# A change to a kernel

A Trainium2 kernel in Tile. Each change is traced through the code before it is run; then its result is given, and at the end why.

## The inputs

From the reference program:

~~~python
D_MODEL = 1024
BATCH = 1
SEQ = 512
DEPTH = 1
HEAD_DIM = 64
RWKV_HEADS = 8
RWKV_WIDTH = RWKV_HEADS * HEAD_DIM
ATT_Q_HEADS = 8
ATT_KV_HEADS = 2
ATT_GROUP = ATT_Q_HEADS // ATT_KV_HEADS
ATT_WIDTH = ATT_Q_HEADS * HEAD_DIM
KV_WIDTH = ATT_KV_HEADS * HEAD_DIM
WINDOW = 128
BLOCK = 128
DECAY_LORA = 32
ICLR_LORA = 32
GATE_LORA = 96
D_FF = 2816
N_BRANCH = 2
RMS_EPS = 1e-6
GN_EPS = 64e-5
RWKV_COLS = 3 * RWKV_WIDTH + DECAY_LORA + ICLR_LORA + GATE_LORA
ATT_COLS = ATT_WIDTH + 2 * KV_WIDTH
GATE_COLS = N_BRANCH * D_MODEL
IN_COLS = RWKV_COLS + ATT_COLS + GATE_COLS
kernel_name = "rwkv7_swa_sink_macaron_hybrid"
_first_inputs = setup_inputs
_narrow_inputs = setup_inputs
~~~

## The kernel

This version passes the check below. Parts that the changes do not touch are left out, as marked.

~~~python
from contextlib import ExitStack, contextmanager
import concourse.bass as bass
import concourse.tile as tile
from concourse import mybir
from concourse._compat import with_exitstack
from concourse.masks import make_identity
F32 = mybir.dt.float32
F32R = mybir.dt.float32r
U8 = mybir.dt.uint8
AF = mybir.ActivationFunctionType
ALU = mybir.AluOpType
AX = mybir.AxisListType
P = 128
T = 512
RW = 512
D = 1024
KT = D // P
DFF = 2816
FT = DFF // P
GROUPS = ((0, 8), (8, 8), (16, 6))
PAIRS = (set(range(4, 22, 2)), set(range(0, 22, 2)))
SUMS = (1, 0, 1, 1)
HT = T // 2
EARLY = 8
ZQ = 1
BMUL = 1
SSQ = (0, 0, 1, 0, 1, 0, 1, 0)
FLUSH = {3: 0}
HD = 64
C = 64
NCH = T // C
NB = T // P
DECAY = 0.6065306597126334
RMS_EPS = 1e-6
GN_EPS = 64e-5
NEG = -1.0e30
PITCH = 4 * (16 * C + 16)
TINY = 1.0e-24
COL_R, COL_K, COL_V, COL_L = 0, 512, 1024, 1536
COL_Q, COL_AK, COL_AV, COL_GR, COL_GA = 1696, 2208, 2336, 2464, 3488
WU = 512
WB = {"a": (3, 3, 3), "b": (3, 3, 3)}
JOBS = ("k0 r0 v0 k1 r1 v1 K V q0 k2 r2 v2 q1 k3 r3 v3 q2 q3 "
        + " ".join([f"g{c}" for c in range(16)] + [f"b{c}" for c in range(8)])).split()
RATIO = 0.65
LUMP = 2560.0
XS = (1, 3, 5, 7)
LATE = 6
GEV = 1
AHEAD = 4
LOE = (1, 1, 0)
WSUM = 1200.0
HOP = 900.0
class InOrder:
    def __init__(self, tc, engine):
        self.tc, self.engine = tc, engine
    def __getattr__(self, name):
        f = getattr(self.engine, name)
        return lambda *a, **k: self.tc.keep_in_program_order(f(*a, **k))
class Counted:
    def __init__(self, pe):
        self.pe, self.clock = pe, 0.0
    def matmul(self, out, lhsT, rhs, **k):
        self.pe.matmul(out, lhsT=lhsT, rhs=rhs, **k)
        self.clock += 4 * max(_free(lhsT) / 2, _free(rhs)) / 2.4
    def transpose(self, out, in_, ident):
        self.pe.transpose(out, in_, ident)
        self.clock += 2 * _free(in_) / 2.4
def interleave(lanes, pe, dense):
# ... lines 70 to 78 left out
        before = pe.clock
# ... lines 80 to 88 left out
def _free(a):
    n = 1
    for d in a.shape[1:]:
        n *= d
    return n
# ... lines 94 to 105 left out
):
    nc = tc.nc
    v, s, g, pe, dma = nc.vector, nc.scalar, nc.gpsimd, nc.tensor, nc.sync
    ALLP = slice(0, P)
    const = ctx.enter_context(tc.tile_pool(name="const", bufs=1))
    big = ctx.enter_context(tc.tile_pool(name="big", bufs=1))
    wpool = ctx.enter_context(tc.tile_pool(name="wpool", bufs=4))
    gp = ctx.enter_context(tc.tile_pool(name="gp", bufs=1))
    dram = ctx.enter_context(tc.tile_pool(name="dram", bufs=1, space=bass.MemoryType.DRAM))
    cur = {}
    ps = ctx.enter_context(tc.tile_pool(name="ps", bufs=4, space=bass.MemoryType.PSUM))
    def debug(name, ap):
        if dbg is not None and name in dbg:
            dma.dma_start(out=dbg[name], in_=ap)
    BUFS = {"g": 10, "w": 10, "t": 4, "hl": 4, "sm": 2, "fs": 2, "pt": 2, "AR": 3, "UV": 2, "GT": 2, "X": 2, "Zq": 2, "GI": 2,
            "bv": 2, "qn": 2, "S": 3, "tb": 2, "gt": 1, "xt": 3, "th": 4, "tl": 4, "rq": 2, "rd": 2, "Z": 2, "YT": 2, "W": 2, "h": 16, "wx": 6, "mg": 16, "o": 2}
    def slot(tag="g", shape=(P, T), dtype=F32, name=None):
        pool = gp if tag in ("g", "t", "hl", "sm", "fs", "gt") else cur["x" if tag in ("xt", "th", "tl", "wx") else "p"]
        return pool.tile(list(shape), dtype, tag=tag, name=name or tag, bufs=BUFS.get(tag, 1))
    @contextmanager
    def phase(name, which="p"):
        with tc.tile_pool(name=name, bufs=1) as p_:
            cur[which] = p_
            yield
    def psmm(st="a"):
        return ps.tile([P, T], F32, tag="mm" + st, name="mm", bufs=1)
    def pssm(st="a"):
        return ps.tile([P, T], F32, tag="sm" + st, name="sm", bufs=3)
    def load_raw(src, nk, nc_, st):
        raw = wpool.tile([P, WU], F32, tag="wr" + st, name="wr", bufs=WB[st][0])
        dma.dma_start(out=raw[:, :nk * nc_].rearrange("p (k c) -> p k c", c=nc_), in_=src)
        return raw
    def split_w(raw, nk, nc_, st, e=None):
        n = nk * nc_
        nb = WB[st]
        hi = wpool.tile([P, WU], F32R, tag="wh" + st, name="wh", bufs=nb[1])
        lo = wpool.tile([P, WU], F32R, tag="wl" + st, name="wl", bufs=nb[2])
        s.copy(out=hi[:, :n], in_=raw[:, :n])
        (e or v).tensor_tensor(out=lo[:, :n], in0=raw[:, :n], in1=hi[:, :n].bitcast(F32), op=ALU.subtract)
        return (hi[:, :n].rearrange("p (k c) -> p k c", c=nc_),
                lo[:, :n].rearrange("p (k c) -> p k c", c=nc_))
    def load_cols(w, c0, ncols, k0=0, k1=KT, st="a", raws=None, e=None):
        r = []
        view = None if raws else w.rearrange("(k p) c -> p k c", p=P)
        step = WU // ncols
        for k in range(k0, k1, step):
            n = min(step, k1 - k)
            raw = raws.pop(0) if raws else load_raw(view[:, k:k + n, c0:c0 + ncols], n, ncols, st)
            hi, lo = split_w(raw, n, ncols, st, e)
            r += [(hi[:, i, :], lo[:, i, :]) for i in range(n)]
        return r
    def mm3(acc, lhs, rhs, first=True, last=True):
        n = len(lhs)
        for k in range(n):
            (ah, al), (bh, bl) = lhs[k], rhs[k]
            pe.matmul(acc, lhsT=ah, rhs=bh, start=(first and k == 0), stop=False)
            pe.matmul(acc, lhsT=ah, rhs=bl, start=False, stop=False)
            pe.matmul(acc, lhsT=al, rhs=bh, start=False, stop=(last and k == n - 1))
    def split(src, hi, lo):
        s.copy(out=hi, in_=src)
        v.tensor_tensor(out=lo, in0=src, in1=hi.bitcast(F32), op=ALU.subtract)
    ident = const.tile([P, P], F32, name="ident")
    make_identity(nc, ident)
    ones = const.tile([P, P], F32, name="ones")
    g.memset(ones, 1.0)
# ... lines 171 to 174 left out
    bones = const.tile([P, P], F32R, name="bones")
    g.tensor_copy(out=bones, in_=bones_)
    eps_rms = const.tile([P, 1], F32, name="eps_rms")
# ... lines 178 to 183 left out
    dma.dma_start(out=fn1[0:KT, :], in_=ffn1_norm[0].rearrange("(n p) -> n p", p=P))
    xtok = []
    first = {}
    def load_x(j):
        t_ = slot("xt", (P, NB, 2 * P))
        dma.dma_start(out=t_, in_=xv[:, :, j * 2 * P:(j + 1) * 2 * P])
        xtok.append(t_)
    def load_first(which, w, u, st):
        view = w.rearrange("(k p) c -> p k c", p=P)
        first.setdefault(which, []).append(load_raw(view[:, 4 * u:4 * u + 4, 0:P], 4, P, st))
# ... lines 194 to 203 left out
    fn1c = const.tile([P, KT], F32, name="fn1c")
    v.tensor_copy(out=fn1c, in_=vps[:, 0:KT])
    xT = [slot("g", name="xT") for k in range(KT)]
    x1d = dram.tile([D, T], F32, name="x1d")
    xh = [big.tile([P, T], F32R, name=f"xh{k}") for k in range(KT)]
    xl = [big.tile([P, T], F32R, name=f"xl{k}") for k in range(KT)]
    xhl = list(zip(xh, xl))
    rs = big.tile([P, T], F32, name="rs")
    def gain_split(k, src, gcol):
        a = s.activation(xh[k], src, AF.Copy, scale=gcol)
        return a, v.scalar_tensor_tensor(out=xl[k], in0=src, scalar=gcol, in1=xh[k].bitcast(F32),
                                         op0=ALU.mult, op1=ALU.subtract)
    ssq_acc = {}
    def ssq_add(k, src, e=None):
        sq = slot("t")
        s.activation(sq, src, AF.Square)
        if k == 0:
            ssq_acc["t"] = sq
        else:
            o = slot("t")
            e = e or (v if k in (1, 3, 5, 7) else g)
            e.tensor_tensor(out=o, in0=ssq_acc["t"], in1=sq, op=ALU.add)
            ssq_acc["t"] = o
    def newton(var, y0, o, tag="t", add=None):
        t_ = slot(tag)
        s.activation(t_, y0, AF.Square)
        if add is None:
            v.tensor_tensor(out=t_, in0=var, in1=t_, op=ALU.mult)
        else:
            v.scalar_tensor_tensor(out=t_, in0=var, scalar=add, in1=t_, op0=ALU.add, op1=ALU.mult)
        v.scalar_tensor_tensor(out=o, in0=t_, scalar=-3.0, in1=y0, op0=ALU.add, op1=ALU.mult)
    def rs_finish():
        p_ = pssm()
        pe.matmul(p_, lhsT=ones, rhs=ssq_acc["t"], start=True, stop=True)
        var = slot("t")
        s.activation(var, p_, AF.Identity, scale=1.0 / D, bias=eps_rms)
        y0 = slot("t")
        s.activation(y0, var, AF.Abs_reciprocal_sqrt)
        m_ = slot("t")
        newton(var, y0, m_)
        v.tensor_scalar(out=rs, in0=m_, scalar1=-0.5, scalar2=None, op0=ALU.mult)
# ... lines 245 to 247 left out
    def first_split(j):
        wgu[j] += load_cols(None, 0, P, 0, 4, st="ab"[j], raws=first["gu"[j]])
    def first_mm(k):
        for j in (0, 1):
            mm3(pgu[j], wgu[j][k:k + 1], xhl[k:k + 1], first=(k == 0), last=(k + 1 == KT))
    def keep(k, p_):
        if k in XS:
            s.copy(out=xT[k], in_=p_)
        else:
            v.tensor_copy(out=xT[k], in_=p_)
# ... lines 258 to 286 left out
        a_ = slot("xt", (P, 4, HT))
# ... lines 288 to 301 left out
    def flush(n=0):
        while len(late) > n:
            tb.append(block_sums(*late.pop(0)))
    def ffn_pair(ws, f):
        def b_(c):
            if c < 4:
                flush()
                return [(tb[j][0][:, c, :], tb[j][1][:, c, :]) for j in range(KT // 2)]
            k, t_ = {4: (0, 0), 5: (1, 0), 6: (1, 1)}[c]
            return [tuple(z[2 * j + k][:, t_ * HT:(t_ + 1) * HT] for z in (xh, xl)) for j in range(KT // 2)]
        raw = []
        for st, w in zip("ab", ws):
# ... lines 314 to 323 left out
            raw.append(q)
        def tt(e, o, a, b, op=ALU.add):
            e.tensor_tensor(out=o, in0=a, in1=b, op=op)
        def prod(which, c):
            o = pssm("ab"[cnt[0] % 2])
            cnt[0] += 1
            for j in (0, 1):
                mm3(o[:, j * HT:(j + 1) * HT], parts(which(j), j), b_(c))
            return o
        def parts(r, j):
            h_, l_ = split_w(r, KT // 2, P, "ab"[j])
            return [(h_[:, k, :], l_[:, k, :]) for k in range(KT // 2)]
        cnt = [0]
        E = [(v, g)[n] for n in SUMS]
        s1 = slot(s1tag[0], name="s1")
        p_ = prod(lambda j: raw[j][0, 0], 4)
        s.copy(out=s1, in_=p_)
        p_ = prod(lambda j: raw[j][0, 1], 5)
        x0 = slot("xt", (P, 2, T))
        tt(v, x0[:, 0], s1, p_)
        S = [slot("wx", (P, WU)) for _ in (0, 1)]
# ... lines 345 to 365 left out
    def ffn_h(wg, wu, f0, nf, pairs, ahead=None):
        hh = []
        def act(gate, up):
            sg = slot("t")
            sv = sg if len(gate.shape) == 2 else sg.rearrange("p (a c) -> p a c", a=2)
            v.tensor_tensor(out=sv, in0=gate, in1=rs if len(gate.shape) == 2 else rs.rearrange("p (a c) -> p a c", a=2),
                            op=ALU.mult)
            s.activation(sg, sg, AF.Silu)
            v.tensor_tensor(out=sv, in0=sv, in1=up, op=ALU.mult)
            h_ = slot("h", dtype=F32R)
            l_ = slot("h", dtype=F32R)
            split(sg, h_, l_)
            hh.append((h_, l_))
        for f in range(f0, f0 + nf):
# ... lines 380 to 391 left out
            if isinstance(pw[0], list):
                w, pw = pw, [pssm(), pssm("b")]
                for j in (0, 1):
                    mm3(pw[j], w[j], xhl)
# ... lines 396 to 400 left out
    for hi_, (f0, nf) in enumerate(GROUPS):
        hh = ffn_h(ffn1_w_gate[0], ffn1_w_up[0], f0, nf, PAIRS[0], [pgu, nextw] if hi_ == 0 else None)
        if hi_ == 0:
            later.close()
            cen = const.tile([P, HD], F32, name="cen")
            for h in (0, 1):
                v.tensor_scalar(out=cen[h * HD:(h + 1) * HD, :], in0=ident[h * HD:(h + 1) * HD, h * HD:(h + 1) * HD],
                                scalar1=-1.0 / HD, scalar2=None, op0=ALU.add)
            gmask = const.tile([P, 6, C], F32, name="gmask")
            g.memset(gmask, 1.0)
            for h in (0, 1):
                sl = gmask[h * HD:(h + 1) * HD]
                for a_, op_ in ((0, ALU.is_gt), (1, ALU.is_gt), (2, ALU.is_ge), (3, ALU.is_ge)):
                    g.affine_select(out=sl[:, a_, :], in_=sl[:, a_, :], compare_op=op_, fill=0.0,
                                    base=0, channel_multiplier=-1, pattern=[[1, C]])
            mcur = const.tile([P, P], F32, name="mcur")
            g.memset(mcur, 1.0)
            g.affine_select(out=mcur, in_=mcur, compare_op=ALU.is_ge, fill=0.0, base=0, channel_multiplier=-1,
                            pattern=[[1, P]])
            pprev = const.tile([P, P], U8, name="pprev")
            pf = slot("t")[:, 0:P]
            g.memset(pf, 1.0)
            g.affine_select(out=pf, in_=pf, compare_op=ALU.is_gt, fill=0.0, base=0, channel_multiplier=-1,
                            pattern=[[1, P]])
            v.tensor_copy(out=pprev, in_=pf)
            negs = const.tile([P, 1], F32, name="negs")
            g.memset(negs, NEG)
            smask = const.tile([P, NCH, C], F32, name="smask")
            g.memset(smask, 1.0)
            g.memset(smask[:, :, 0:1], 0.0)
            ctiny = const.tile([P, 1], F32, name="ctiny")
            g.memset(ctiny, -TINY)
            ctiny2 = const.tile([P, 1], F32, name="ctiny2")
            g.memset(ctiny2, TINY)
            eps_gn = const.tile([P, 1], F32, name="eps_gn")
            g.memset(eps_gn, GN_EPS)
            rows = {}
            vin = slot("vin", (P, P))
            g.memset(vin, 0.0)
            pos = 0
            def add_rows(name, ap, n):
                nonlocal pos
                g.dma_start(out=vin[pos:pos + n, 0:ap.shape[-1]], in_=ap)
                rows[name] = pos
                pos += n
# ... lines 446 to 449 left out
            g.dma_start(out=vin[pos:pos + 1, :].rearrange("p (a b c) -> p a b c", a=2, b=2),
                        in_=rwkv_mu[:, 1536:1600].rearrange("p (a c) -> p a c", a=2).unsqueeze(2).broadcast_to([1, 2, 2, 32]))
            pos += 1
            for nm, ap in (("w0", rwkv_w0), ("a0", rwkv_a0), ("k_k", rwkv_k_k), ("k_a", rwkv_k_a),
                           ("ln_w", rwkv_ln_w), ("ln_b", rwkv_ln_b)):
                add_rows(nm, ap[0].rearrange("(n p) -> n p", p=P), 4)
            add_rows("r_k", rwkv_r_k[0].rearrange("(n h) d -> n (h d)", h=2), 4)
# ... lines 457 to 461 left out
            NV = pos
            vps = pssm()
            pe.transpose(vps[:, 0:P], vin, ident)
            vec = const.tile([P, NV], F32, name="vec")
            v.tensor_copy(out=vec, in_=vps[:, 0:NV])
            def col(name, i=0):
                return vec[:, rows[name] + i:rows[name] + i + 1]
            mu0 = rows["mu"]
            omu = const.tile([P, 15], F32, name="omu")
            v.tensor_scalar(out=omu, in0=vec[:, mu0:mu0 + 15], scalar1=-1.0, scalar2=1.0, op0=ALU.mult, op1=ALU.add)
            hkk = const.tile([P, 4], F32, name="hkk")
            v.tensor_scalar(out=hkk, in0=vec[:, rows["k_k"]:rows["k_k"] + 4], scalar1=0.5, scalar2=None, op0=ALU.mult)
            omka = const.tile([P, 4], F32, name="omka")
            v.tensor_scalar(out=omka, in0=vec[:, rows["k_a"]:rows["k_a"] + 4], scalar1=-1.0, scalar2=1.0,
                            op0=ALU.mult, op1=ALU.add)
            hlnw = const.tile([P, 4], F32, name="hlnw")
            v.tensor_scalar(out=hlnw, in0=vec[:, rows["ln_w"]:rows["ln_w"] + 4], scalar1=-0.5, scalar2=None, op0=ALU.mult)
            qkg = const.tile([P, 2], F32, name="qkg")
            v.tensor_tensor(out=qkg[:, 0:1], in0=col("qn"), in1=col("kn"), op=ALU.mult)
            v.tensor_scalar(out=qkg[:, 1:2], in0=qkg[:, 0:1], scalar1=-0.5 * HD ** -0.5, scalar2=None, op0=ALU.mult)
            sink = const.tile([P, 8], F32, name="sink")
            g.dma_start(out=sink, in_=attn_sinks.partition_broadcast(P) if len(attn_sinks.shape) == 1
                        else attn_sinks[0].partition_broadcast(P))
        for k in range(KT):
# ... lines 486 to 488 left out
            v.tensor_tensor(out=t_, in0=pd, in1=rsh, op=ALU.mult)
            v.tensor_tensor(out=xT[k], in0=xT[k], in1=t_, op=ALU.add)
            if hi_ == len(GROUPS) - 1:
                gain_split(k, xT[k], col("mix_norm", k))
                ssq_add(k, xT[k])
                dma.dma_start(out=x1d[k * P:(k + 1) * P, :], in_=xT[k])
# ... lines 495 to 499 left out
    def evac_shift(p_, mi, o, n=P):
        pt = slot("pt", (P, T + 4))
        g.memset(pt[:, 0:1], 0.0)
        v.tensor_tensor(out=pt[:n, 1:T + 1], in0=p_[:n], in1=rs[:n], op=ALU.mult)
        s.activation(o[:n], pt[:n, 1:T + 1], AF.Copy, scale=omu[:n, mi:mi + 1])
        v.scalar_tensor_tensor(out=o[:n], in0=pt[:n, 0:T], scalar=vec[:n, mu0 + mi:mu0 + mi + 1],
                               in1=o[:n], op0=ALU.mult, op1=ALU.add)
        return o
# ... lines 508 to 524 left out
    lod = dram.tile([3, RW, T], F32, name="lod")
    raw = load_raw(win.rearrange("(k p) c -> p k c", p=P)[:, :, COL_L:COL_L + HD], KT, HD, "a")
    lw = []
    for u in (0, 1):
        hi, lo = (wpool.tile([P, WU], F32R, tag=t_, name=t_, bufs=WB["a"][1]) for t_ in ("wha", "wla"))
# ... lines 530 to 538 left out
    p1 = pssm("b")
# ... lines 540 to 547 left out
    s.copy(out=la, in_=l0)
    for r_ in (slice(32, 64), slice(96, P)):
        v.tensor_tensor(out=la[r_], in0=l0[r_], in1=la[r_].bitcast(F32), op=ALU.subtract)
    gd = dram.tile([2 * D, T], F32, name="gd")
    COLS = {"k": COL_K, "r": COL_R, "v": COL_V, "q": COL_Q, "K": COL_AK, "V": COL_AV, "g": COL_GR, "b": 0}
    SHIFT = {"k": 4, "r": 0, "v": 8}
# ... lines 554 to 582 left out
    def next_job():
        for n, what in enumerate(jobs):
            c, i = what[0], int(what[1:] or 0)
            if c == "b" and not yas or c in SHIFT and i > begun["p"] + 1 or c == "q" and i > begun["a"] + 1:
                continue
            return jobs.pop(n)
        return None
# ... lines 590 to 621 left out
    def load_yas():
        for i in range(4):
            o = slot("t")
            dma.dma_start(out=o, in_=yd_[(4 + i) * P:(5 + i) * P, :])
            h_, l_ = (slot("w", dtype=F32R, name="yas") for _ in (0, 1))
            split(o, h_, l_)
            yas.append((h_, l_))
    jobs = list(JOBS)
    sp = Counted(pe)
    dense = dense_stream()
    def need(*whats):
        while not all(w_ in done for w_ in whats):
            yield 300.0
    for i in range(4):
        cs = slice(i * P, (i + 1) * P)
        for kind in range(3):
            pz = pssm()
            if kind == 2:
                mm3(pz, [(wg_h[0:96, cs], wg_l[0:96, cs])], [(lg[0][0:96], lg[1][0:96])])
            else:
                r0 = HD * kind
                pe.matmul(pz, lhsT=wa_h[r0:r0 + HD, cs], rhs=la[r0:r0 + HD], start=True, stop=False)
                pe.matmul(pz, lhsT=wa_l[r0:r0 + 32, cs], rhs=la[r0:r0 + 32], start=False, stop=True)
            if kind < 2:
                next(dense)
            o = slot("g")
            if kind == 2:
                s.copy(out=o, in_=pz)
            else:
                gate = s.activation(o, pz, AF.Sigmoid, bias=col(("w0", "a0")[kind], i))
            dma.dma_start(out=lod[kind, cs, :], in_=o)
    with tc.issue_after(gate.ins):
# ... lines 654 to 656 left out
    gis = [dram.tile([2 * NCH * PITCH], F32, name="gi", bufs=2) for _ in (0, 1)]
    for a in gis:
        a = a[:].rearrange("(p c) -> p c", p=P)
        dma.dma_start(out=a[:, 0:T], in_=zero)
        dma.dma_start(out=a[:, T:], in_=zero[:, 0:a.shape[1] - T])
    def head_sums(x_, sx="a"):
        hi = slot("t", dtype=F32R, name="hi")
        s.copy(out=hi, in_=x_)
        lo = slot("t", dtype=F32R, name="lo")
        v.tensor_tensor(out=lo, in0=x_, in1=hi.bitcast(F32), op=ALU.subtract)
        yield WSUM
        o = pssm(sx)
        pe.matmul(o, lhsT=bones, rhs=hi, start=True, stop=False)
        pe.matmul(o, lhsT=bones, rhs=lo, start=False, stop=True)
        sp.clock += 430.0
        return o
    def rsqrt(o, x_, add=0.0):
        s.activation(o, x_, AF.Ln, bias=add)
        s.activation(o, o, AF.Exp, scale=-0.5)
    def lod_load(kind, i):
        o = slot("g")
        dma.dma_start(out=o, in_=lod[kind, i * P:(i + 1) * P, :])
        return o
    yd_ = dram.tile([D, T], F32, name="yd_")
    def prep(i):
        begun["p"] = max(begun["p"], i)
        yield from need(*(c + str(i) for c in "krv"))
        km, rm, vm = (done.pop(c + str(i)) for c in "krv")
        sg = lod_load(0, i)
        av = lod_load(1, i)
        AR = slot("AR", (P, NCH, 2, C))
        c3 = lambda ap: ap.rearrange("p (n c) -> p n c", c=C)
        sc = slot("g")
        v.tensor_tensor_scan(out=sc, data0=smask.rearrange("p n c -> p (n c)"), data1=sg, initial=0.0,
                             op0=ALU.mult, op1=ALU.add)
        eM = slot("hl", (P, NCH))
        s.activation(eM, c3(sc)[:, :, 31], AF.Exp, scale=-DECAY)
        dc = slot("g")
        v.tensor_tensor(out=c3(dc), in0=c3(sc), in1=c3(sc)[:, :, 31:32].broadcast_to([P, NCH, C]),
                        op=ALU.subtract)
        v.tensor_tensor(out=sg, in0=dc, in1=sg, op=ALU.subtract)
        yield 1500.0
        E1, E2, E3 = sg, sc, dc
        s.activation(E1, sg, AF.Exp, scale=-DECAY)
        s.activation(E2, dc, AF.Exp, scale=-DECAY)
        s.activation(E3, dc, AF.Exp, scale=DECAY)
        q = slot("hl", (P, NCH), name="qn")
        v.tensor_tensor(out=q[:, 0:NCH - 1], in0=eM[:, 1:NCH], in1=c3(E2)[:, 0:NCH - 1, C - 1], op=ALU.mult)
        yield 500.0
        sq = slot("t")
        s.activation(sq, km, AF.Square, scale=col("k_k", i))
        pss = yield from head_sums(sq)
        yield 500.0
        var = slot("t")
        s.activation(var, pss, AF.Relu, bias=ctiny)
        y0 = slot("t")
        rsqrt(y0, var, ctiny2)
        m_ = slot("t")
        newton(var, y0, m_, add=TINY)
        yield 3000.0
        nkk = slot("t")
        v.scalar_tensor_tensor(out=nkk, in0=km, scalar=hkk[:, i:i + 1], in1=m_, op0=ALU.mult, op1=ALU.mult)
        v.tensor_tensor(out=AR[:, :, 0, :], in0=c3(nkk), in1=c3(E1), op=ALU.mult)
        yield 1000.0
        BK = slot("BK", (P, NCH, 2, C))
        HS = (slice(0, HD), slice(HD, P))
        v.scalar_tensor_tensor(out=nkk, in0=nkk, scalar=-1.0, in1=av, op0=ALU.mult, op1=ALU.mult)
        for h in (0, 1):
            v.tensor_tensor(out=BK[HS[h], :, h, :], in0=c3(nkk)[HS[h]], in1=c3(E3)[HS[h]], op=ALU.mult)
        yield 1200.0
        s.activation(av, av, AF.Identity, scale=col("k_a", i), bias=omka[:, i:i + 1])
        v.tensor_tensor(out=km, in0=km, in1=av, op=ALU.mult)
        for h in (0, 1):
            v.tensor_tensor(out=BK[HS[h], :, 1 - h, :], in0=c3(km)[HS[h]], in1=c3(E3)[HS[h]], op=ALU.mult)
        yield 1200.0
        v.tensor_tensor(out=AR[:, :, 1, :], in0=c3(rm), in1=c3(E2), op=ALU.mult)
        yield 1000.0
        while i > 1 and i - 2 not in ended:
            yield 300.0
        GT = slot("GT", (P, NCH // 2, 2, 6, C))
        for n in range(NCH // 2):
            for h in (0, 1):
                pg = pssm()[:, 0:6 * C].rearrange("p (a c) -> p a c", c=C)
                for m in (0, 1):
                    sp.matmul(pg[:, m:4:2, :], lhsT=BK[HS[h], 2 * n + m, :, :],
                              rhs=AR[HS[h], 2 * n + m, :, :], start=True, stop=True)
                sp.transpose(pg[:, 4:6, :], BK[:, 2 * n + h, :, :].rearrange("p a c -> p (a c)"), ident)
                v.tensor_tensor(out=GT[:, n, h, :, :], in0=pg, in1=gmask, op=ALU.mult)
                yield 0.0
        pvv = pssm()
        for n in range(NCH):
            ns = slice(n * C, (n + 1) * C)
            sp.matmul(pvv[HD:P, ns], lhsT=vm[0:HD, ns], rhs=cen[0:HD, :], start=True, stop=True)
            sp.matmul(pvv[0:HD, ns], lhsT=vm[HD:P, ns], rhs=cen[HD:P, :], start=True, stop=True)
        UV = slot("UV", (P, NCH, 2, C))
        s.copy(out=UV[HD:P, :, 0, :], in_=c3(pvv)[HD:P])
        v.tensor_copy(out=UV[0:HD, :, 1, :], in_=c3(pvv)[0:HD])
        st[i] = dict(AR=AR, GT=GT, UV=UV, q=q)
        yield 500.0
        v.scalar_tensor_tensor(out=rm, in0=rm, scalar=col("r_k", i), in1=km, op0=ALU.mult, op1=ALU.mult)
        pb = yield from head_sums(rm)
        bv = slot("bv")
        v.tensor_tensor(out=bv, in0=pb, in1=vm, op=ALU.mult)
        st[i]["bv"] = bv
        yield 0.0
    def blocks(t, b, i, j):
        base = t[:, i * b:(i + 1) * b, j * b:(j + 1) * b]
        ap = [list(q_) for q_ in base.ap]
        return bass.AP(tensor=base.tensor, offset=base.offset, ap=[ap[0], [2 * b * 17, 8 // b], ap[1], ap[2]])
    def bmm(o, a_, b_, pr, n, b, r=None):
        r = r or b
        np_ = o.shape[0]
        pv_ = pr[0:np_, 0:n * r * b * b].rearrange("p (m s c u) -> p m s c u", m=n, s=r, c=b)
        sh = [np_, r, b, b]
        for m in range(n):
            v.tensor_tensor(out=pv_[:, m], in0=a_[:, m].unsqueeze(2).broadcast_to(sh),
                            in1=b_[:, m].rearrange("p u c -> p c u").unsqueeze(1).broadcast_to(sh), op=ALU.mult)
        v.tensor_reduce(out=o, in_=pv_, axis=AX.X, op=ALU.add)
    def solve(i, st):
        GT = st["GT"]
        GI = slot("GI", (P, NCH, C))
        U = slot("U", (HD, 16, 16))
        Y = slot("Y", (HD, 16, 16))
        Yf = Y.rearrange("p s u -> p (s u)")
        Uf = U.rearrange("p s u -> p (s u)")
        g.memset(Y, 0.0)
        g.memset(Yf[:, 0:256:17], 1.0)
        tm = dram.tile([2 * NCH * PITCH], F32, name="tm", bufs=2)
        yd = dram.tile([HD, 256], F32, name="yd", bufs=2)
        gi = gis[i % 2]
        def mats(a, h):
            return a[h * NCH * PITCH:(h + 1) * NCH * PITCH].rearrange("(n z) -> n z", z=PITCH)[:, 0:C * C].rearrange(
                "n (s c) -> s n c", c=C)
        def diag(a, b, n, off):
            a = a[:].rearrange("(m z) -> m z", z=PITCH * b // C)[0:n]
            ap = [list(q_) for q_ in a.ap]
            return bass.AP(tensor=a.tensor, offset=a.offset + off, ap=[ap[0], [C, 16], [1, 16]])
        for h in (0, 1):
            for m in (0, 1):
                dma.dma_start(out=mats(tm, h)[:, m:NCH:2, :], in_=GT[h * HD:(h + 1) * HD, :, h, m, :])
        dma.dma_start(out=U, in_=diag(tm, 16, HD, 0))
        U1 = slot("U1", (P, 1, 16, 16))
        for r in range(4):
            dma.dma_start(out=U1[r * 32:r * 32 + 32, 0], in_=diag(tm, 32, 32, 16))
        yield 4500.0
        v.tensor_copy(out=Yf[:, 1:256:34], in_=Uf[:, 1:256:34])
        for b in (2, 4, 8):
            pr = slot("pr", (P, 512))
            V = slot("V", (HD, 64))[:, 0:8 * b].rearrange("p (m s c) -> p m s c", s=b, c=b)
            bmm(V, blocks(Y, b, 0, 0), blocks(U, b, 0, 1), pr, 8 // b, b)
            bmm(blocks(Y, b, 0, 1), V, blocks(Y, b, 1, 1), pr, 8 // b, b)
            yield 1500.0
        dma.dma_start(out=yd, in_=Yf)
        Y0, Y1 = slot("Y0", (P, 1, 4, 16)), slot("Y1", (P, 1, 16, 16))
        ydv = yd.rearrange("(m o) e -> m o e", o=2)
        for r in range(4):
            dma.dma_start(out=Y0[r * 32:r * 32 + 32].rearrange("p a s c -> p (a s c)"), in_=ydv[:, 0, r * 64:r * 64 + 64])
            dma.dma_start(out=Y1[r * 32:r * 32 + 32].rearrange("p a s c -> p (a s c)"), in_=ydv[:, 1, :])
        dma.dma_start(out=diag(gi, 16, HD, 0), in_=Y)
        yield 4500.0
        pr = slot("pr", (P, 512))
        W, X = slot("W", (P, 1, 4, 16)), slot("W", (P, 1, 4, 16))
        for o, a_, b_ in ((W, Y0, U1), (X, W, Y1)):
            for r in (0, 2):
                bmm(o[:, 0, r:r + 2], a_[:, :, r:r + 2], b_, pr, 1, 16, 2)
            yield 2000.0
        for r in range(4):
            a = diag(gi, 32, 32, 16)
            dma.dma_start(out=a[:, r * 4:r * 4 + 4, :], in_=X[r * 32:r * 32 + 32, 0])
        for h in (0, 1):
            dma.dma_start(out=GI[h * HD:(h + 1) * HD], in_=mats(gi, h))
        yield 4500.0
        st["GI"] = GI
    def wkv(i, sx):
        while st[i] is None or "GI" not in st[i]:
            yield 300.0
        AR, GT, UV, GI, q = (st[i][n_] for n_ in ("AR", "GT", "UV", "GI", "q"))
        HS = (slice(0, HD), slice(HD, P))
        OS = (slice(HD, P), slice(0, HD))
        Y1T = slot("YT", (P, 256))
        Y1Tv = Y1T.rearrange("p (n c) -> p n c", c=32)
        v.transpose(Y1Tv[0:32], GI[0:32, :, 0:32])
        v.transpose(Y1Tv[64:96], GI[64:96, :, 0:32])
        yield 1800.0
        p1 = pssm(sx)
        for n in range(NCH):
            for h in (0, 1):
                r0 = h * HD
                sp.matmul(p1[r0 + 32:r0 + HD, n * 32:(n + 1) * 32], lhsT=GT[r0:r0 + 32, n // 2, h, n % 2, 32:],
                          rhs=Y1Tv[r0:r0 + 32, n, :], start=True, stop=True)
        P1 = slot("YT", (P, 256))
        for r0 in (32, 96):
            s.copy(out=P1[r0:r0 + 32], in_=p1[r0:r0 + 32, 0:256])
        yield 1000.0
        p2 = pssm(sx)
        for n in range(NCH):
            for h in (0, 1):
                r0 = h * HD
                sp.matmul(p2[r0:r0 + 32, n * 32:(n + 1) * 32], lhsT=P1[r0 + 32:r0 + HD, n * 32:(n + 1) * 32],
                          rhs=GI[r0 + 32:r0 + HD, n, 32:64], start=True, stop=True)
        p2v = p2[:, 0:256].rearrange("p (n c) -> p n c", c=32)
        v.tensor_copy(out=GI[0:32, :, 32:64], in_=p2v[0:32])
        s.copy(out=GI[64:96, :, 32:64], in_=p2v[64:96])
        for h in (0, 1):
            g.tensor_copy(out=GT[HS[h], :, h, 0:2, :], in_=AR[HS[h], :, 0, :].rearrange("p (n m) c -> p n m c", m=2))
        ysb = slot("o")
        yield 1000.0
        for n in range(NCH):
            ns = slice(n * C, (n + 1) * C)
            last = n == NCH - 1
            pc = pssm(sx)
            px, pu, pz, py, pr_ = (pc[:, j * C:(j + 1) * C] for j in range(5))
            for h in (0, 1):
                ks_ = slice(0, P) if n else OS[h]
                sp.matmul(px[HS[h]], lhsT=GT[ks_, n // 2, h, n % 2, :], rhs=UV[ks_, n, h, :], start=True, stop=True)
            X = slot("X", (P, C))
            s.copy(out=X, in_=px)
            if n > 0 and not last:
                Zq = slot("Zq", (P, C))
                for h in (0, 1):
                    if ZQ:
                        s.activation(Zq[HS[h]], UV[HS[h], n, h, :], AF.Copy, scale=q[HS[h], n:n + 1])
                    else:
                        g.tensor_scalar(out=Zq[HS[h]], in0=UV[HS[h], n, h, :], scalar1=q[HS[h], n:n + 1], scalar2=None,
                                        op0=ALU.mult)
            yield HOP
            if n > 0:
                for h in (0, 1):
                    sp.matmul(pr_[HS[h]], lhsT=UV[HS[h], n, h, :], rhs=AR[HS[h], n, 1, :], start=True, stop=True)
            for h in (0, 1):
                sp.matmul(pu[HS[h]], lhsT=GI[HS[h], n, :], rhs=X[HS[h]], start=True, stop=True)
            v.tensor_copy(out=UV[HS[0], n, 0, :], in_=pu[HS[0]])
            s.copy(out=UV[HS[1], n, 1, :], in_=pu[HS[1]])
            if n > 0:
                s.copy(out=ysb[:, ns], in_=pr_)
            yield HOP
            if not last:
                for h in (0, 1):
                    sp.matmul(pz[HS[h]], lhsT=GT[:, n // 2, n % 2, 4 + h, :], rhs=UV[:, n, h, :], start=True, stop=True)
                for h in (0, 1):
                    if n == 0:
                        v.tensor_scalar(out=UV[HS[h], 1, h, :], in0=pz[HS[h]], scalar1=q[HS[h], 0:1], scalar2=None,
                                        op0=ALU.mult)
                    else:
                        v.scalar_tensor_tensor(out=UV[HS[h], n + 1, h, :], in0=pz[HS[h]], scalar=q[HS[h], n:n + 1],
                                               in1=Zq[HS[h]], op0=ALU.mult, op1=ALU.add)
            for h in (0, 1):
                sp.matmul(py[HS[h]], lhsT=UV[:, n, h, :], rhs=GT[:, n // 2, h, 2 + n % 2, :], start=True, stop=True)
            if n == 0:
                s.copy(out=ysb[:, ns], in_=py)
            else:
                v.tensor_tensor(out=ysb[:, ns], in0=py, in1=ysb[:, ns], op=ALU.add)
            yield HOP
        ended.append(i)
        gl = slot("pt", (P, T + 4), name="gl")[:, 0:T]
        dma.dma_start(out=gl, in_=lod[2, i * P:(i + 1) * P, :])
        sq = slot("t")
        s.activation(sq, ysb, AF.Square)
        yield 800.0
        pv_ = yield from head_sums(sq, sx)
        var = slot("t")
        s.activation(var, pv_, AF.Identity, scale=1.0 / HD, bias=eps_gn)
        y0 = slot("t")
        rsqrt(y0, var)
        m_ = slot("t")
        newton(var, y0, m_)
        yield 4000.0
        v.tensor_tensor(out=ysb, in0=ysb, in1=m_, op=ALU.mult)
        v.tensor_scalar(out=ysb, in0=ysb, scalar1=hlnw[:, i:i + 1], scalar2=col("ln_b", i),
                        op0=ALU.mult, op1=ALU.add)
        v.tensor_tensor(out=ysb, in0=ysb, in1=st[i]["bv"], op=ALU.add)
        v.tensor_tensor(out=ysb, in0=ysb, in1=gl, op=ALU.mult)
        debug(f"yr{i}", ysb)
        if i < 3:
            dma.dma_start(out=yd_[i * P:(i + 1) * P, :], in_=ysb)
        ys[i] = ysb
        yield 0.0
    def qk_norm(x_, gcol, o):
        sq = slot("w", name="tb")
        s.activation(sq, x_, AF.Square)
        yield 1000.0
        pss = yield from head_sums(sq, "b")
        yield 500.0
        var = slot("w", name="tb")
        s.activation(var, pss, AF.Identity, scale=1.0 / HD, bias=eps_rms)
        y0 = slot("w", name="tb")
        rsqrt(y0, var)
        newton(var, y0, y0, "w")
        v.scalar_tensor_tensor(out=o, in0=x_, scalar=gcol, in1=y0, op0=ALU.mult, op1=ALU.mult)
    def att_kv():
        yield from need("K", "V")
        kn, vT = done.pop("K"), done.pop("V")
        yield from qk_norm(kn, qkg[:, 1:2], kn)
        ks = slot("w", name="ks")
        for h in (0, 1):
            dma.dma_start(out=ks[h * HD:(h + 1) * HD, :], in_=kn[(1 - h) * HD:(2 - h) * HD, :])
        pvt = pssm("b")
        for b in range(NB):
            sp.transpose(pvt[:, b * P:(b + 1) * P], vT[:, b * P:(b + 1) * P], ident)
        vtok = slot("w", name="vtok")
        s.copy(out=vtok, in_=pvt)
        vdif = slot("vdif")
        s.copy(out=vdif[:, 0:P], in_=pvt[:, 0:P])
        v.tensor_tensor(out=vdif[:, P:], in0=pvt[:, P:], in1=vtok[:, 0:3 * P], op=ALU.subtract)
        kvs.append(((kn, ks), *(a.rearrange("p (b c) -> p b c", c=P) for a in (vtok, vdif))))
        yield 5000.0
    def att_q(i):
        begun["a"] = i
        yield from need(f"q{i}")
        qr = done.pop(f"q{i}")
        sq = slot("w", name="tb")
        s.activation(sq, qr, AF.Square)
        yield 1000.0
        pq = pssm("b")[:, 0:2 * NB].rearrange("p (b h) -> p b h", h=2)
        for b in range(NB):
            sp.matmul(pq[:, b, :], lhsT=sq[:, b * P:(b + 1) * P], rhs=bones.bitcast(F32)[:, 0:P:HD], start=True, stop=True)
        rq = slot("rq", (P, 4, NB, 2))
        var, y0, t0, o = (rq[:, j] for j in range(4))
        v.tensor_tensor(out=var, in0=pq, in1=rsc[:, 1, :].unsqueeze(2).broadcast_to([P, NB, 2]), op=ALU.mult)
        v.tensor_scalar(out=var, in0=var, scalar1=RMS_EPS, scalar2=None, op0=ALU.add)
        rsqrt(y0, var)
        v.tensor_tensor(out=t0, in0=y0, in1=y0, op=ALU.mult)
        v.tensor_tensor(out=t0, in0=t0, in1=var, op=ALU.mult)
        v.tensor_scalar(out=t0, in0=t0, scalar1=-0.5, scalar2=1.5, op0=ALU.mult, op1=ALU.add)
        v.tensor_tensor(out=o, in0=t0, in1=y0, op=ALU.mult)
        v.tensor_tensor(out=o, in0=o, in1=rsc[:, 0, :].unsqueeze(2).broadcast_to([P, NB, 2]), op=ALU.mult)
        qs_.append((qr, o))
        yield 1500.0
    def att(i):
        yield from att_q(i)
        (qn, rq), (kd, vtv, vdv) = qs_[i], kvs[0]
        kv = i // 2
        po = pssm("b")
        for h in (0, 1):
            hq = 2 * i + h
            hs = slice(h * HD, (h + 1) * HD)
            S = slot("w", name="S")
            Sv = S.rearrange("p (b c) -> p b c", c=P)
            for b2 in (0, 1):
                pS = pssm("b")
                pSv = pS.rearrange("p (b a c) -> p b a c", b=2, a=2)
                for bb in (0, 1):
                    b = 2 * b2 + bb
                    qs = qn[hs, b * P:(b + 1) * P]
                    if b == 0:
                        sp.matmul(pSv[:, 0, 1, :], lhsT=qs, rhs=kd[(kv + h) % 2][hs, 0:P], start=True, stop=True)
                    else:
                        sp.matmul(pSv[:, bb, :, :], lhsT=qs, rhs=kd[(kv + h) % 2][hs, (b - 1) * P:(b + 1) * P],
# ... lines 1005 to 1042 left out
        s.copy(out=o, in_=po)
        dma.dma_start(out=yd_[(4 + i) * P:(5 + i) * P, :], in_=o)
# ... lines 1045 to 1048 left out
    def lane_p(j):
        for i in (j, j + 2):
            while i > 1 and st[i - 1] is None:
                yield 300.0
            yield from prep(i)
            yield from solve(i, st[i])
    def lane_w(j):
        for i in (j, j + 2):
            yield from wkv(i, "ab"[j])
    def lane_a():
        yield from att_kv()
        for i in range(4):
            yield from att(i)
        yield 3000.0
        load_yas()
        yield 3000.0
# ... lines 1065 to 1122 left out
    fs = const.tile([P, NB, 8], F32, name="fs")
    ov = out[0].rearrange("(b p) d -> p b d", p=P)
    for hi_, (f0, nf) in enumerate(GROUPS):
        hh = ffn_h(ffn2_w_gate[0], ffn2_w_up[0], f0, nf, PAIRS[1])
        if hi_ == 0:
# ... lines 1128 to 1130 left out
            rcol = const.tile([P, NB], F32, name="rcol")
# ... lines 1132 to 1145 left out
            def down(f, b):
                bs = slice(b * P, (b + 1) * P)
                mm3(pds[b], [(a[:, bs], c[:, bs]) for a, c in hh[f:f + 1]], wd[f:f + 1],
                    first=(f == 0), last=(f + 1 == nf))
# ... lines 1150 to 1177 left out
_INS = ["x", "ffn1_norm", "ffn1_w_gate", "ffn1_w_up", "ffn1_w_down", "mix_norm", "w_in", "rwkv_mu", "rwkv_w0",
# ... lines 1179 to 1181 left out
_OUTS = [((1, 512, 1024), "float32")]
def kernel(**inputs):
# ... lines 1184 to 1190 left out
    for name in _INS:
        a = _np.ascontiguousarray(inputs[name])
        arrays[f"in_{name}_dram"] = a
        args.append(nc.dram_tensor(f"in_{name}_dram", a.shape, _mybir.dt.from_np(a.dtype), kind="ExternalInput").ap())
    for i, (shape, dtype) in enumerate(_OUTS):
        dt = _mybir.dt.from_np(_np.dtype(dtype))
        args.append(nc.dram_tensor(f"out_{i}_dram", shape, dt, kind="ExternalOutput").ap())
# ... lines 1198 to 1203 left out
~~~

## The check

Each version is built for the chip and then run in the instruction-level simulator with its race detector on. The run must end, and the outputs must be finite and agree with the reference within bounds. A version can fail by a data race, a semaphore race, a deadlock, NaN or inf, wrong values, a read of memory that it has not written, or a refusal by the build. The simulator fills memory that was never written with NaN and refuses most reads of bytes that still belong to an earlier tile. Tile gives a tile its slot at its first write; tiles of one tag take their slots in the order in which the code first writes them, while other ready work may be reordered; a deadlock over slots is found when the kernel is built.

## Change 1, to the kernel above

~~~diff
--- before.py
+++ after.py
@@ -117,7 +117,7 @@
     def debug(name, ap):
         if dbg is not None and name in dbg:
             dma.dma_start(out=dbg[name], in_=ap)
-    BUFS = {"g": 10, "w": 10, "t": 4, "hl": 4, "sm": 2, "fs": 2, "pt": 2, "AR": 3, "UV": 2, "GT": 2, "X": 2, "Zq": 2, "GI": 2,
+    BUFS = {"g": 10, "w": 8, "t": 4, "hl": 6, "sm": 2, "fs": 2, "pt": 2, "AR": 2, "UV": 2, "GT": 2, "X": 2, "Zq": 2, "GI": 2,
             "bv": 2, "qn": 2, "S": 3, "tb": 2, "gt": 1, "xt": 3, "th": 4, "tl": 4, "rq": 2, "rd": 2, "Z": 2, "YT": 2, "W": 2, "h": 16, "wx": 6, "mg": 16, "o": 2}
     def slot(tag="g", shape=(P, T), dtype=F32, name=None):
         pool = gp if tag in ("g", "t", "hl", "sm", "fs", "gt") else cur["x" if tag in ("xt", "th", "tl", "wx") else "p"]
@@ -406,11 +406,11 @@
             for h in (0, 1):
                 v.tensor_scalar(out=cen[h * HD:(h + 1) * HD, :], in0=ident[h * HD:(h + 1) * HD, h * HD:(h + 1) * HD],
                                 scalar1=-1.0 / HD, scalar2=None, op0=ALU.add)
-            gmask = const.tile([P, 6, C], F32, name="gmask")
+            gmask = const.tile([P, 3, C], F32, name="gmask")
             g.memset(gmask, 1.0)
             for h in (0, 1):
                 sl = gmask[h * HD:(h + 1) * HD]
-                for a_, op_ in ((0, ALU.is_gt), (1, ALU.is_gt), (2, ALU.is_ge), (3, ALU.is_ge)):
+                for a_, op_ in ((1, ALU.is_ge), (2, ALU.is_gt)):
                     g.affine_select(out=sl[:, a_, :], in_=sl[:, a_, :], compare_op=op_, fill=0.0,
                                     base=0, channel_multiplier=-1, pattern=[[1, C]])
             mcur = const.tile([P, P], F32, name="mcur")
@@ -716,7 +716,7 @@
         yield 3000.0
         nkk = slot("t")
         v.scalar_tensor_tensor(out=nkk, in0=km, scalar=hkk[:, i:i + 1], in1=m_, op0=ALU.mult, op1=ALU.mult)
-        v.tensor_tensor(out=AR[:, :, 0, :], in0=c3(nkk), in1=c3(E1), op=ALU.mult)
+        v.tensor_tensor(out=AR[:, :, 1, :], in0=c3(nkk), in1=c3(E1), op=ALU.mult)
         yield 1000.0
         BK = slot("BK", (P, NCH, 2, C))
         HS = (slice(0, HD), slice(HD, P))
@@ -729,19 +729,23 @@
         for h in (0, 1):
             v.tensor_tensor(out=BK[HS[h], :, 1 - h, :], in0=c3(km)[HS[h]], in1=c3(E3)[HS[h]], op=ALU.mult)
         yield 1200.0
-        v.tensor_tensor(out=AR[:, :, 1, :], in0=c3(rm), in1=c3(E2), op=ALU.mult)
+        v.tensor_tensor(out=AR[:, :, 0, :], in0=c3(rm), in1=c3(E2), op=ALU.mult)
         yield 1000.0
         while i > 1 and i - 2 not in ended:
             yield 300.0
-        GT = slot("GT", (P, NCH // 2, 2, 6, C))
-        for n in range(NCH // 2):
+        GT = slot("GT", (P, NCH, 2, 4, C))
+        for h in (0, 1):
+            g.memset(GT[HS[1 - h], :, h, 3, :], 0.0)
+            g.tensor_copy(out=GT[HS[h], :, h, 3, :], in_=AR[HS[h], :, 0, :])
+        for n in range(0, NCH, 2):
             for h in (0, 1):
-                pg = pssm()[:, 0:6 * C].rearrange("p (a c) -> p a c", c=C)
+                pg = pssm()[:, 0:6 * C].rearrange("p (m a c) -> p m a c", m=2, c=C)
                 for m in (0, 1):
-                    sp.matmul(pg[:, m:4:2, :], lhsT=BK[HS[h], 2 * n + m, :, :],
-                              rhs=AR[HS[h], 2 * n + m, :, :], start=True, stop=True)
-                sp.transpose(pg[:, 4:6, :], BK[:, 2 * n + h, :, :].rearrange("p a c -> p (a c)"), ident)
-                v.tensor_tensor(out=GT[:, n, h, :, :], in0=pg, in1=gmask, op=ALU.mult)
+                    bk_ = BK[HS[h], n + m, :, :]
+                    sp.matmul(pg[:, m, 1:3, :], lhsT=bk_, rhs=AR[HS[h], n + m, :, :], start=True, stop=True)
+                    sp.transpose(pg[:, m, 0, :], bk_.rearrange("p a c -> p (a c)"), ident[HS[h], HS[h]])
+                v.tensor_tensor(out=GT[:, n:n + 2, h, 0:3, :], in0=pg,
+                                in1=gmask.unsqueeze(1).broadcast_to([P, 2, 3, C]), op=ALU.mult)
                 yield 0.0
         pvv = pssm()
         for n in range(NCH):
@@ -774,7 +778,9 @@
         v.tensor_reduce(out=o, in_=pv_, axis=AX.X, op=ALU.add)
     def solve(i, st):
         GT = st["GT"]
-        GI = slot("GI", (P, NCH, C))
+        GI = slot("GI", (P, NCH, P))
+        for h in (0, 1):
+            g.memset(GI[h * HD:(h + 1) * HD, :, (1 - h) * HD:(2 - h) * HD], 0.0)
         U = slot("U", (HD, 16, 16))
         Y = slot("Y", (HD, 16, 16))
         Yf = Y.rearrange("p s u -> p (s u)")
@@ -792,8 +798,7 @@
             ap = [list(q_) for q_ in a.ap]
             return bass.AP(tensor=a.tensor, offset=a.offset + off, ap=[ap[0], [C, 16], [1, 16]])
         for h in (0, 1):
-            for m in (0, 1):
-                dma.dma_start(out=mats(tm, h)[:, m:NCH:2, :], in_=GT[h * HD:(h + 1) * HD, :, h, m, :])
+            dma.dma_start(out=mats(tm, h), in_=GT[h * HD:(h + 1) * HD, :, h, 2, :])
         dma.dma_start(out=U, in_=diag(tm, 16, HD, 0))
         U1 = slot("U1", (P, 1, 16, 16))
         for r in range(4):
@@ -824,7 +829,7 @@
             a = diag(gi, 32, 32, 16)
             dma.dma_start(out=a[:, r * 4:r * 4 + 4, :], in_=X[r * 32:r * 32 + 32, 0])
         for h in (0, 1):
-            dma.dma_start(out=GI[h * HD:(h + 1) * HD], in_=mats(gi, h))
+            dma.dma_start(out=GI[h * HD:(h + 1) * HD, :, h * HD:(h + 1) * HD], in_=mats(gi, h))
         yield 4500.0
         st["GI"] = GI
     def wkv(i, sx):
@@ -836,13 +841,13 @@
         Y1T = slot("YT", (P, 256))
         Y1Tv = Y1T.rearrange("p (n c) -> p n c", c=32)
         v.transpose(Y1Tv[0:32], GI[0:32, :, 0:32])
-        v.transpose(Y1Tv[64:96], GI[64:96, :, 0:32])
+        v.transpose(Y1Tv[64:96], GI[64:96, :, HD:HD + 32])
         yield 1800.0
         p1 = pssm(sx)
         for n in range(NCH):
             for h in (0, 1):
                 r0 = h * HD
-                sp.matmul(p1[r0 + 32:r0 + HD, n * 32:(n + 1) * 32], lhsT=GT[r0:r0 + 32, n // 2, h, n % 2, 32:],
+                sp.matmul(p1[r0 + 32:r0 + HD, n * 32:(n + 1) * 32], lhsT=GT[r0:r0 + 32, n, h, 2, 32:],
                           rhs=Y1Tv[r0:r0 + 32, n, :], start=True, stop=True)
         P1 = slot("YT", (P, 256))
         for r0 in (32, 96):
@@ -853,76 +858,81 @@
             for h in (0, 1):
                 r0 = h * HD
                 sp.matmul(p2[r0:r0 + 32, n * 32:(n + 1) * 32], lhsT=P1[r0 + 32:r0 + HD, n * 32:(n + 1) * 32],
-                          rhs=GI[r0 + 32:r0 + HD, n, 32:64], start=True, stop=True)
+                          rhs=GI[r0 + 32:r0 + HD, n, r0 + 32:r0 + HD], start=True, stop=True)
         p2v = p2[:, 0:256].rearrange("p (n c) -> p n c", c=32)
         v.tensor_copy(out=GI[0:32, :, 32:64], in_=p2v[0:32])
-        s.copy(out=GI[64:96, :, 32:64], in_=p2v[64:96])
+        s.copy(out=GI[64:96, :, 96:P], in_=p2v[64:96])
         for h in (0, 1):
-            g.tensor_copy(out=GT[HS[h], :, h, 0:2, :], in_=AR[HS[h], :, 0, :].rearrange("p (n m) c -> p n m c", m=2))
+            g.tensor_copy(out=GT[HS[h], :, h, 2, :], in_=AR[HS[h], :, 1, :])
         ysb = slot("o")
+        y4 = ysb.rearrange("p (n h c) -> p n h c", h=2, c=C)
+        qb = slot("hl", (P, NCH))
+        s.copy(out=qb[HS[0]], in_=q[HS[1]])
+        qs = q[HS[0]], qb[HS[0]]
         yield 1000.0
         for n in range(NCH):
-            ns = slice(n * C, (n + 1) * C)
+            yo = y4[HS[n % 2], n // 2]
             last = n == NCH - 1
             pc = pssm(sx)
-            px, pu, pz, py, pr_ = (pc[:, j * C:(j + 1) * C] for j in range(5))
+            px, pz = (pc[:, j * P:(j + 1) * P].rearrange("p (h c) -> p h c", c=C) for j in (0, 1))
+            pu = pc[:, 2 * P:2 * P + C]
+            ks_ = slice(0, P)
             for h in (0, 1):
-                ks_ = slice(0, P) if n else OS[h]
-                sp.matmul(px[HS[h]], lhsT=GT[ks_, n // 2, h, n % 2, :], rhs=UV[ks_, n, h, :], start=True, stop=True)
+                if n == 0:
+                    ks_ = OS[h]
+                sp.matmul(px[:, h, :], lhsT=GT[ks_, n, h, 2:4, :], rhs=UV[ks_, n, h, :], start=True, stop=True)
             X = slot("X", (P, C))
-            s.copy(out=X, in_=px)
+            s.copy(out=X[HS[0]], in_=px[HS[0], 0, :])
+            v.tensor_copy(out=X[HS[1]], in_=px[HS[0], 1, :])
             if n > 0 and not last:
-                Zq = slot("Zq", (P, C))
+                Zq = slot("Zq", (HD, 2, C))
                 for h in (0, 1):
-                    if ZQ:
-                        s.activation(Zq[HS[h]], UV[HS[h], n, h, :], AF.Copy, scale=q[HS[h], n:n + 1])
-                    else:
-                        g.tensor_scalar(out=Zq[HS[h]], in0=UV[HS[h], n, h, :], scalar1=q[HS[h], n:n + 1], scalar2=None,
-                                        op0=ALU.mult)
+                    s.activation(Zq[:, h, :], UV[HS[h], n, h, :], AF.Copy, scale=q[HS[h], n:n + 1])
             yield HOP
-            if n > 0:
-                for h in (0, 1):
-                    sp.matmul(pr_[HS[h]], lhsT=UV[HS[h], n, h, :], rhs=AR[HS[h], n, 1, :], start=True, stop=True)
-            for h in (0, 1):
-                sp.matmul(pu[HS[h]], lhsT=GI[HS[h], n, :], rhs=X[HS[h]], start=True, stop=True)
+            sp.matmul(pu, lhsT=GI[:, n, :], rhs=X, start=True, stop=True)
             v.tensor_copy(out=UV[HS[0], n, 0, :], in_=pu[HS[0]])
             s.copy(out=UV[HS[1], n, 1, :], in_=pu[HS[1]])
             if n > 0:
-                s.copy(out=ysb[:, ns], in_=pr_)
+                s.copy(out=yo, in_=px[HS[1]])
             yield HOP
+            for h in (0, 1):
+                if last:
+                    sp.matmul(pz[HS[1], h, :], lhsT=GT[:, n, h, 1, :], rhs=UV[:, n, h, :], start=True, stop=True)
+                else:
+                    sp.matmul(pz[:, h, :], lhsT=GT[:, n, h, 0:2, :], rhs=UV[:, n, h, :], start=True, stop=True)
             if not last:
                 for h in (0, 1):
-                    sp.matmul(pz[HS[h]], lhsT=GT[:, n // 2, n % 2, 4 + h, :], rhs=UV[:, n, h, :], start=True, stop=True)
-                for h in (0, 1):
                     if n == 0:
-                        v.tensor_scalar(out=UV[HS[h], 1, h, :], in0=pz[HS[h]], scalar1=q[HS[h], 0:1], scalar2=None,
+                        v.tensor_scalar(out=UV[HS[h], 1, h, :], in0=pz[HS[0], h, :], scalar1=qs[h][:, 0:1], scalar2=None,
                                         op0=ALU.mult)
                     else:
-                        v.scalar_tensor_tensor(out=UV[HS[h], n + 1, h, :], in0=pz[HS[h]], scalar=q[HS[h], n:n + 1],
-                                               in1=Zq[HS[h]], op0=ALU.mult, op1=ALU.add)
-            for h in (0, 1):
-                sp.matmul(py[HS[h]], lhsT=UV[:, n, h, :], rhs=GT[:, n // 2, h, 2 + n % 2, :], start=True, stop=True)
+                        v.scalar_tensor_tensor(out=UV[HS[h], n + 1, h, :], in0=pz[HS[0], h, :], scalar=qs[h][:, n:n + 1],
+                                               in1=Zq[:, h, :], op0=ALU.mult, op1=ALU.add)
             if n == 0:
-                s.copy(out=ysb[:, ns], in_=py)
+                s.copy(out=yo, in_=pz[HS[1]])
             else:
-                v.tensor_tensor(out=ysb[:, ns], in0=py, in1=ysb[:, ns], op=ALU.add)
+                v.tensor_tensor(out=yo, in0=pz[HS[1]], in1=yo, op=ALU.add)
             yield HOP
         ended.append(i)
         gl = slot("pt", (P, T + 4), name="gl")[:, 0:T]
         dma.dma_start(out=gl, in_=lod[2, i * P:(i + 1) * P, :])
+        y3 = ysb.rearrange("p (n c) -> p n c", c=C)
         sq = slot("t")
         s.activation(sq, ysb, AF.Square)
         yield 800.0
-        pv_ = yield from head_sums(sq, sx)
-        var = slot("t")
-        s.activation(var, pv_, AF.Identity, scale=1.0 / HD, bias=eps_gn)
-        y0 = slot("t")
-        rsqrt(y0, var)
-        m_ = slot("t")
-        newton(var, y0, m_)
-        yield 4000.0
-        v.tensor_tensor(out=ysb, in0=ysb, in1=m_, op=ALU.mult)
-        v.tensor_scalar(out=ysb, in0=ysb, scalar1=hlnw[:, i:i + 1], scalar2=col("ln_b", i),
+        sums, y0 = slot("hl", (P, NCH)), slot("hl", (P, NCH))
+        v.tensor_reduce(out=sums, in_=sq.rearrange("p (n c) -> p n c", c=C), axis=AX.X, op=ALU.add)
+        v.tensor_scalar(out=sums, in0=sums, scalar1=1.0 / HD, scalar2=GN_EPS, op0=ALU.mult, op1=ALU.add)
+        rsqrt(y0, sums)
+        v.tensor_tensor(out=sums, in0=sums, in1=y0, op=ALU.mult)
+        v.tensor_tensor(out=sums, in0=sums, in1=y0, op=ALU.mult)
+        v.scalar_tensor_tensor(out=y0, in0=sums, scalar=-3.0, in1=y0, op0=ALU.add, op1=ALU.mult)
+        v.tensor_tensor(out=y3, in0=y3, in1=y0.unsqueeze(2).broadcast_to([P, NCH, C]), op=ALU.mult)
+        yield 3000.0
+        pt_ = pssm(sx)
+        for b in range(NB):
+            sp.transpose(pt_[:, b * P:(b + 1) * P], ysb[:, b * P:(b + 1) * P], ident)
+        v.tensor_scalar(out=ysb, in0=pt_, scalar1=hlnw[:, i:i + 1], scalar2=col("ln_b", i),
                         op0=ALU.mult, op1=ALU.add)
         v.tensor_tensor(out=ysb, in0=ysb, in1=st[i]["bv"], op=ALU.add)
         v.tensor_tensor(out=ysb, in0=ysb, in1=gl, op=ALU.mult)
~~~

### Trace

1. The hunks.
- `BUFS`: `w` 10→8, `hl` 4→6, `AR` 3→2.
- `gmask`: `[P,3,C]`, slot 0 ones, slot 1 `is_ge`, slot 2 `is_gt`.
- `AR`: the `nkk` term moves to index 1, the `rm` term to index 0.
- `GT`: `(P,NCH,2,4,C)`; slot 3 is memset and copied on GpSimd; `pg` is viewed `[p,2,3,64]`, with one transpose per chunk and head.
- `solve`: `GI` is `(P,NCH,P)` with zeroed off-blocks; the `tm` DMA reads slot 2; the `GI` DMA writes the diagonal blocks.
- `wkv` before the loop: new `GI` and `GT` indices, new `y4`, `qb` (tag `hl`), `qs`.
- `wkv` loop: `px`, `pz` span 128 partitions of `pc`; one `pu` matmul; `Zq` is `(HD,2,C)`.
- `wkv` tail: `tensor_reduce` replaces `head_sums`; `sums`, `y0` on `hl`; four transposes into `pt_`.

2. Masks and slots. `pg[:, m, 1:3, :]` takes `rhs=AR[HS[h], n + m, :, :]`, so slot 1 is the r product (`is_ge`) and slot 2 the a product (`is_gt`), the same pairing as before. `n` runs 0, 2, 4, 6 with `m` 0, 1, covering chunks 0 to 7. `pg` uses 384 columns, inside one 512-column bank. The transpose turns `[64,128]` into `[128,64]` with `ident[HS[h], HS[h]]` starting on the partitions of `bk_`. All four TensorE writes of one `pg` use rows `HS[h]`, one row tile.

3. Is all of `GT` written? Slots 0 to 2 come from `v.tensor_tensor(out=GT[:, n:n + 2, h, 0:3, :]...)` on 128 partitions. Slot 3 gets `HS[1 - h]` from the memset and `HS[h]` from the copy. Complete.

4. `GI`. The memset covers columns 64:128 for rows 0:64 and columns 0:64 for rows 64:128; the DMA fills the two diagonal blocks. Head 1 indices shift by 64: `HD:HD + 32`, `r0 + 32:r0 + HD` = 96:128, `96:P`. `lhsT=GI[:, n, :]` is block-diagonal, so the single `pu` matmul equals the two old ones.

5. The new read of `q`. Its only writer is `v.tensor_tensor(out=q[:, 0:NCH - 1], in0=eM[:, 1:NCH], ...)`: columns 0 to 6 of 8. The old readers were `q[HS[h], 0:1]` and `q[HS[h], n:n + 1]` under `not last`, so n ≤ 6. The added line is `s.copy(out=qb[HS[0]], in_=q[HS[1]])`, which reads partitions 64:128, columns 0 to 7. Does anything write column 7 under the name `qn`? `prep` hands `q` to `st[i]` with no further write, and `solve` does not touch it. Bytes 28 to 31 of each of those 64 partitions are read unwritten, in each of the four `wkv` calls.

6. What those bytes hold. The printed `hl` tiles number five per `i` (`eM`, `q`, `qb`, `sums`, `y0`), 20 over 6 slots. For i = 0 and 1 the slot of `q` is either fresh or left by an `hl` tile in lines left out. `q` of i = 3 is written only after `st[2]` is set, which follows `0 in ended`; by then `eM0`, `q0`, `eM1`, `q1`, `qb0`, `eM2`, `q2`, `eM3` are eight tiles, so slots are being reused. `eM` is written over all 8 columns, so column 7 of a reused slot can still belong to an earlier tile, a read the simulator refuses. On a fresh slot it is a read of never-written memory. Column 7 of `qb` has no reader, since `qs[h][:, n:n + 1]` stops at n = 6, so the values would not be spoiled; the fault is the read.

7. Loop, n = 0. `ks_ = OS[h]`: h = 0 uses rows 64:128 and writes `px[:, 0, :]`, columns 0:64; h = 1 uses rows 0:64 and writes `px[:, 1, :]`, columns 64:128. `lhsT=GT[ks_, n, h, 2:4, :]` has 128 columns, so both write all four quadrants of the bank of `pc`. The old outputs `px[HS[h]]` lay in disjoint quadrants. The Trainium skill, "PSUM — Partial Sum Buffer", states that TensorE writes from different row tiles of one tiling mode into one bank and quadrant collide and that software must synchronise them. The two matmuls are adjacent and both on TensorE, which Tile keeps in queue order only, so no wait separates them. This is a second fault, a bank conflict, later in `wkv` than the copy.

8. Loop, n = 3 and n = 7. `ks_` is reset to `slice(0, P)` each trip, so all matmuls use the full rows. `px[HS[0]]` is the X term; `px[HS[1]]` is r times state, with zeros of slot 3 against the v rows. `pz[HS[0]]` is the state update, `pz[HS[1]]` the y term. At n = 7 only `pz[HS[1], h, :]` is written and only it is read. Every matmul has `start=True, stop=True`, so cleared bits cost nothing. Columns 0:128, 128:256 and 256:320 do not overlap.

9. Operand partitions. The Trainium skill, "VectorE: DVE Perf Modes", says the back end compares the start partitions of the SBUF inputs, pointer scalar included. `scalar=qs[h]` and `in1=Zq[:, h, :]` both start at 0, and `in0` is PSUM. The `yo` add has one SBUF and one PSUM input. The `Zq` activation takes input and scale from the same `HS[h]`. The GpSimd additions touch SBUF only.

10. Tail. `yo = y4[HS[n % 2], n // 2]` puts token `(n%2)*64+t` on partitions and `(block, head, channel)` on columns; n = 0 to 7 covers all of `ysb`. The reduce sums 64 channels per token and head. `(sums - 3) * y0` is −2/sqrt(var), and `hlnw` carries −0.5. Transposing block b gives `[(h c), 128 tokens]`, the layout of `bv` and `gl`. The arithmetic holds.

11. Slots. `hl` peaks at `q0`, `q1`, `qb0`, `qb1`, `eM2`, `q2`, six of six; `q0` and `qb0` end with the loop, before `sums` and `y0`. `AR0` is last read by `g.tensor_copy(out=GT[HS[h], :, h, 2, :], ...)` ahead of the loop, which needs only `GI`, `YT` and `pssm` slots, so `AR2` gets its slot. The removed `head_sums` and `newton` calls lower the demand on `t`. `load_yas` holds 8 `w` tiles, exactly the new count, after the last `att`; some of the other `w` users are left out.

12. Space per partition: `GT` +8192, `GI` +4096, `Zq` +512, `AR` −4096, `w` −4096, `gmask` −768 bytes, net +3840 plus two `hl` slots. The total cannot be formed from the printed lines.

13. Weighing. The printed lines give no refusal by the build and no slot cycle. Two faults remain. The copy of `q[HS[1]]` needs only `q` and an `hl` slot and precedes the n = 0 matmuls of the same `wkv`; it reads unwritten column 7 on every schedule. The row-tile conflict on `px` comes after it in the code and ranks second. The forecast is a failure on the read of unwritten bytes of `q`.

Verdict before the run: it reads memory that it has not written, or goes out of bounds (chance of passing: 4 in 100).

### Result

The version read memory that it had not written, or went out of bounds.

~~~text
RuntimeError: Attempt to read data for sbuf tensor qn_4614 (id: 839) accessed memory that's partially uninitialized
~~~

## Why change 1 failed

Another version passed the same check. Against the failing version:

~~~diff
--- before.py
+++ after.py
@@ -867,7 +867,7 @@
         ysb = slot("o")
         y4 = ysb.rearrange("p (n h c) -> p n h c", h=2, c=C)
         qb = slot("hl", (P, NCH))
-        s.copy(out=qb[HS[0]], in_=q[HS[1]])
+        s.copy(out=qb[HS[0], 0:NCH - 1], in_=q[HS[1], 0:NCH - 1])
         qs = q[HS[0]], qb[HS[0]]
         yield 1000.0
         for n in range(NCH):
@@ -876,14 +876,16 @@
             pc = pssm(sx)
             px, pz = (pc[:, j * P:(j + 1) * P].rearrange("p (h c) -> p h c", c=C) for j in (0, 1))
             pu = pc[:, 2 * P:2 * P + C]
-            ks_ = slice(0, P)
-            for h in (0, 1):
-                if n == 0:
-                    ks_ = OS[h]
-                sp.matmul(px[:, h, :], lhsT=GT[ks_, n, h, 2:4, :], rhs=UV[ks_, n, h, :], start=True, stop=True)
             X = slot("X", (P, C))
-            s.copy(out=X[HS[0]], in_=px[HS[0], 0, :])
-            v.tensor_copy(out=X[HS[1]], in_=px[HS[0], 1, :])
+            if n == 0:
+                for h in (0, 1):
+                    sp.matmul(pc[HS[h], 0:C], lhsT=GT[OS[h], n, h, 2, :], rhs=UV[OS[h], n, h, :], start=True, stop=True)
+                s.copy(out=X, in_=pc[:, 0:C])
+            else:
+                for h in (0, 1):
+                    sp.matmul(px[:, h, :], lhsT=GT[:, n, h, 2:4, :], rhs=UV[:, n, h, :], start=True, stop=True)
+                s.copy(out=X[HS[0]], in_=px[HS[0], 0, :])
+                v.tensor_copy(out=X[HS[1]], in_=px[HS[0], 1, :])
             if n > 0 and not last:
                 Zq = slot("Zq", (HD, 2, C))
                 for h in (0, 1):
~~~

The message names `qn`, the tile `q` from `slot("hl", (P, NCH), name="qn")`. Its one writer, `v.tensor_tensor(out=q[:, 0:NCH - 1], ...)`, fills columns 0 to 6 of `NCH` = 8. The change adds `s.copy(out=qb[HS[0]], in_=q[HS[1]])`, which reads all 8 columns of partitions 64 to 127: 64 × 4 = 256 of its 64 × 32 = 2048 bytes were never written, hence "partially uninitialized". The deciding rule comes from the message: the simulator refuses most reads, this copy's among them, of bytes that the tile has not written, used later or not. The partial write also stands in the kernel before the change, where every reader, `q[HS[h], 0:1]` and `q[HS[h], n:n + 1]` under `not last`, stopped at column 6.

The repair `s.copy(out=qb[HS[0], 0:NCH - 1], in_=q[HS[1], 0:NCH - 1])` is a cure: it copies the seven written columns, all that `qs[h][:, n:n + 1]` reads for n ≤ 6. By the code a chip would copy stale bytes into column 7 of `qb`, which has no reader, so only the checker objects.

The trace's second fault, the n = 0 matmuls into `px[:, h, :]` from two row tiles on shared quadrants (a collision by the Trainium skill, "PSUM — Partial Sum Buffer"), is absent from the passing version: they write `pc[HS[h], 0:C]`, disjoint quadrants. Its effect alone: not run.

The trace in hindsight. The forecast was right. Step 5 decided it: `q[:, 0:NCH - 1]` writes columns 0 to 6, the new copy reads column 7. Step 6 left open whether the slot was fresh or reused; the message reports uninitialized bytes and does not say which `i`. It shows that a read of `q` was refused first, as step 13 ranked it. The run also shows that the build found room and no slot cycle, which steps 11 and 12 rested on left-out lines. Step 7's conflict was not reported before the run stopped at the copy; alone it was not run.

To carry over. When a change adds a copy of a whole tile, compare its slice with the slices that the tile's writers cover: a tile written as `0:NCH - 1` was safe only because each old reader took one column under `not last`.
